# A change to a kernel

A Trainium2 kernel in Tile. Each change is traced through the code before it is run; then its result is given, and at the end why.

## The inputs

From the reference program:

~~~python
D_MODEL = 1024
BATCH = 1
SEQ = 1024
DEPTH = 2
GRID_W = 64
CTX_LEN = 256
HEAD_DIM = 64
ATTN_HEADS = 8
ATTN_KV_HEADS = 2
ATTN_GROUP = ATTN_HEADS // ATTN_KV_HEADS
ATTN_WIDTH = ATTN_HEADS * HEAD_DIM
KV_WIDTH = ATTN_KV_HEADS * HEAD_DIM
ATTN_SCALE = HEAD_DIM ** -0.5
Q_BLOCK = 128
ROPE_THETA = 10000.0
HYENA_WIDTH = 256
HYENA_ORDER = 2
SHORT_CONV = 3
FILTER_BANDS = 16
FILTER_EMB = 1 + 2 * FILTER_BANDS
FILTER_HIDDEN = 64
HYENA_TARGET = 1e-2
HYENA_FAST_DECAY_PCT = 0.3
HYENA_SLOW_DECAY_PCT = 1.5
HYENA_MIN_DECAY = math.log(HYENA_TARGET) / HYENA_SLOW_DECAY_PCT
HYENA_MAX_DECAY = math.log(HYENA_TARGET) / HYENA_FAST_DECAY_PCT
GLA_HEADS = 4
GLA_DK = 32
GLA_DV = 64
GLA_K_WIDTH = GLA_HEADS * GLA_DK
GLA_V_WIDTH = GLA_HEADS * GLA_DV
GLA_GATE_RANK = 16
GLA_GATE_TAU = 16.0
GLA_CHUNK = 64
MIX_WIDTH = ATTN_WIDTH + HYENA_WIDTH + GLA_V_WIDTH
FFN_HIDDEN = -(-8 * D_MODEL // (3 * 256)) * 256
N_MOD = 6
NORM_EPS = 1e-6
IN_WIDTH = sum(IN_SPLITS)
~~~

The reference program's inputs, by name, type and shape:

~~~text
x: float32 [1, 1024, 1024]
c: float32 [1, 1024]
ctx: float32 [1, 256, 1024]
c_ctx: float32 [1024]
ada_w: float32 [2, 1024, 6144]
ada_b: float32 [2, 6144]
norm1_g: float32 [2, 1024]
w_in: float32 [2, 1024, 2336]
q_norm_g: float32 [2, 64]
k_norm_g: float32 [2, 64]
hy_conv_w: float32 [2, 3, 768]
hy_conv_b: float32 [2, 768]
filt_w1: float32 [2, 33, 64]
filt_b1: float32 [2, 64]
filt_w2: float32 [2, 64, 64]
filt_b2: float32 [2, 64]
filt_w3: float32 [2, 64, 1024]
filt_freq: float32 [2, 64]
hy_bias: float32 [2, 2, 256]
gla_gate_w: float32 [2, 2, 16, 128]
gla_gate_b: float32 [2, 2, 128]
out_norm_g: float32 [2, 1024]
w_out: float32 [2, 1024, 1024]
norm2_g: float32 [2, 1024]
ffn_w1: float32 [2, 1024, 2816]
ffn_w3: float32 [2, 1024, 2816]
ffn_w2: float32 [2, 2816, 1024]
final_norm_g: float32 [1024]
~~~

## The kernel

This version passes the check below. Parts that the changes do not touch are left out, as marked.

~~~python
import math
from contextlib import ExitStack
import numpy as np
import concourse.bass as bass
import concourse.tile as tile
from concourse import mybir
F32 = mybir.dt.float32
F32R = mybir.dt.float32r
BF16 = mybir.dt.bfloat16
U32 = mybir.dt.uint32
AF = mybir.ActivationFunctionType
ALU = mybir.AluOpType
AX = mybir.AxisListType
P = 128
D = 1024
KC = D // P
NLAT, NCTX = 1024, 256
NTOK = NLAT + NCTX
BLK = [(0, 512), (512, 512), (1024, 256)]
DEPTH = 2
HID = 2816
NHC = HID // P
EPS = 1e-6
TWO_PI = 2.0 * math.pi
MAGIC = 1.5 * 2.0 ** 23
C_Q, C_K, C_V, C_HY, C_GQ, C_GK, C_GV, C_GR, C_GF = 0, 512, 640, 768, 1536, 1664, 1792, 2048, 2304
R_ADAB, R_N1, R_N2, R_CW, R_CB, R_HB, R_GB, R_ON, R_END = 0, 48, 56, 64, 82, 88, 92, 94, 102
def _round12(a):
    b = np.asarray(a, np.float32).view(np.uint32).astype(np.uint64)
    b = (b + 0x7FF + ((b >> 12) & 1)) & ~np.uint64(0xFFF)
    return b.astype(np.uint32).view(np.float32)
def _hilo(m):
    m = np.asarray(m, np.float64)
    hi = _round12(m.astype(np.float32))
    lo = _round12((m - hi).astype(np.float32))
    return hi, lo
def _pk(m):
    t, k = m.shape
    return np.stack([x.reshape(t // P, P, k).transpose(1, 0, 2).reshape(P, -1) for x in _hilo(m)])
# ... lines 40 to 55 left out
    def half(L):
        k, s = np.arange(L // 2), np.arange(L // 2)
        return np.cos(np.pi * (2 * k[None] + 1) * (2 * s[:, None] + 1) / (2 * L))
# ... lines 59 to 88 left out
OFF = {}
# ... lines 90 to 93 left out
DFT_W = _o
HYB = {1024: 6, 512: 4, 256: 8, "my": 6, "spec": 3, "t": 2}
class Builder:
    def __init__(self, tc, A, out, dbg=None):
        self.tc, self.nc, self.A, self.out = tc, tc.nc, A, out
        self.dbg = dbg or {}
        self.uid = 0
        self.epoch, self.sines = None, []
    def nm(self, s):
        self.uid += 1
        return f"{s}_{self.uid}"
    def dump(self, name, ap):
        if name in self.dbg:
            self.nc.sync.dma_start(out=self.dbg[name], in_=ap)
    def pool(self, name, bufs=1, **kw):
        return self.tc.tile_pool(name=self.nm(name), bufs=bufs, **kw)
    def t(self, pool, shape, dt, tag, bufs=None):
        kw = {} if bufs is None else {"bufs": bufs}
        return pool.tile(shape, dt, name=self.nm(tag), tag=tag, **kw)
    def ps(self, role=None):
        role = self.role if role is None else role
        if role is None:
            role = self.cyc[self.nps % len(self.cyc)]
            self.nps += 1
        banks = self.banks[role]
        self.turn[role] = (self.turn[role] + 1) % len(banks)
        return self.psum.tile([P, 512], F32, name=self.nm("ps"), tag=f"ps{banks[self.turn[role]]}", bufs=1)
    def roles(self, *banks):
        self.banks, self.turn = banks, [-1] * len(banks)
    def act_table(self, name):
        if self.epoch is not None:
            self.epoch.__exit__(None, None, None)
        ins = self.nc.scalar.preload_act_table_set(name)
        self.tc.keep_in_program_order(ins)
        for i in self.sines:
            self.tc.add_manual_dep(ins.ins, i.ins.name,
                                   mybir.DependencyInfo(mybir.DependencyClass.NoSync, mybir.DependencyReason.DATA), reason="sine")
        self.sines = []
        self.epoch = self.tc.issue_after(getattr(ins, "ins", ins))
        self.epoch.__enter__()
    def mm(self, out, w, x, start, stop, **kw):
        self.nc.tensor.matmul(out, w, x, start=start, stop=stop, **kw)
    def mm3(self, out, w, x, start, stop, **kw):
        self.mm(out, w[0], x[0], start, False, **kw)
        self.mm(out, w[0], x[1], False, False, **kw)
        self.mm(out, w[1], x[0], False, stop, **kw)
    def tr(self, out, in_, n=P):
        self.nc.tensor.transpose(out, in_, self.ident[:n, :n])
    def lo(self, eng, out, x, hi):
        eng.tensor_tensor(out=out, in0=x, in1=hi.bitcast(F32), op=ALU.subtract)
# ... lines 144 to 156 left out
    def setup(self, es):
# ... lines 158 to 160 left out
        self.psum = es.enter_context(tc.tile_pool(name="psum", bufs=8, space=bass.MemoryType.PSUM))
        self.const = es.enter_context(tc.tile_pool(name="const", bufs=1, side="right"))
        self.dram = es.enter_context(tc.tile_pool(name="dram", bufs=1, space=bass.MemoryType.DRAM))
# ... lines 164 to 199 left out
    def vectors(self, vp, silb, ahead):
        nc, A = self.nc, self.A
        for srcs in ((("c", None, 8), ("c_ctx", None, 8)),
# ... lines 203 to 227 left out
            for n, dst, cnt in srcs:
                if dst is not None:
                    o = ps[:, at[n]:at[n] + 2 * cnt].rearrange("p (l c) -> p l c", l=2)
                    nc.vector.tensor_scalar_mul(self.vecs[:, :, dst:dst + cnt], o, -0.5 if n == "out_norm_g" else 1.0)
    def ada_bias(self, l, part, c0, n):
        r = R_ADAB + part * 8 + c0 // P
        m = part * 8 + c0 // P
        return self.mod[l][:, m:m + n, :], self.vec[l][:, r:r + n].unsqueeze(2).to_broadcast([P, n, 2])
    def ada_raw(self, l, part, k, wp):
        raw = self.t(wp, [P, D], F32, "ada", 6)
        self.ada_last = self.nc.sync.dma_start(out=raw, in_=self.A["ada_w"][l, k * P:(k + 1) * P, part * D:(part + 1) * D])
        return raw
# ... lines 240 to 272 left out
        def finish():
            ps = self.ps(1)
            for w in range(2):
                self.mm(ps[64 * w:64 * w + 64], self.ones[:, :64], acc[w], True, True)
            rows = self.t(wp, [P, 512], F32, "nacc", 1)[:65]
            nc.scalar.copy(rows, ps[:65])
            ps = self.ps(1)[:, :4 * 65].rearrange("p (m r) -> p m r", m=4)
            for m in range(4):
                self.tr(ps[:, m], rows[:, m * P:(m + 1) * P], 65)
            out, bias = self.ada_bias(l, part, c0, 4)
            nc.vector.tensor_tensor(out=out, in0=ps[:, :, 0:65:64], in1=bias, op=ALU.add)
        return finish
    def norm_scale(self, l, which):
        nc = self.nc
        sc = self.mod[l][:, (1 if which == 1 else 4) * 8:(1 if which == 1 else 4) * 8 + 8, :]
        g = self.vec[l][:, (R_N1 if which == 1 else R_N2):(R_N1 if which == 1 else R_N2) + 8]
        a = self.t(self.const, [P, 8, 2], F32, f"nsc{l}{which}")
        nc.vector.tensor_scalar(out=a, in0=sc, scalar1=-0.5, scalar2=-0.5, op0=ALU.mult, op1=ALU.add)
        nc.vector.tensor_tensor(out=a, in0=a, in1=g.unsqueeze(2).to_broadcast([P, 8, 2]), op=ALU.mult)
        return a
# ... lines 293 to 308 left out
    def inv_rms(self, ps, m, tp):
        nc = self.nc
        r = self.t(tp, [P, 4], F32, "nrs", 3)[:, :m]
        nc.vector.tensor_scalar(out=r, in0=ps, scalar1=EPS, scalar2=None, op0=ALU.add)
        nc.gpsimd.tensor_tensor(out=r, in0=r, in1=self.mh[:, :m], op=ALU.pow)
        return r
    def spread(self, r, n, tp):
        dg = self.t(tp, [P, 4, P], F32, "nsq", 2)[:, :n // P]
        for j in range(n // P):
            self.nc.vector.tensor_scalar(out=dg[:, j], in0=self.ident, scalar1=r[:, j:j + 1], scalar2=-2.0, op0=ALU.mult, op1=ALU.mult)
        ps = self.ps(1)[:, :n]
        self.mm(ps, self.ones, dg.rearrange("p j t -> p (j t)"), True, True)
        return ps
# ... lines 322 to 335 left out
    def load_w(self, src, n=P, wp=None, raws=None, lo_eng=None):
        nc = self.nc
        raw = self.t(raws or self.wp, [P, KC, P], F32, "raw", 1)
        nc.sync.dma_start(out=raw[:, :, :n], in_=src.rearrange("(k p) c -> p k c", p=P))
        if wp:
            hl = self.t(wp, [P, 2, KC, P], F32R, "hl", 1)
        else:
            self.nhl = 1 - self.nhl
            hl = self.hl[:, self.nhl * 2048:self.nhl * 2048 + 2048].rearrange("p (s k c) -> p s k c", s=2, k=KC)
        self.split(raw[:, :, :n], hl[:, 0, :, :n], hl[:, 1, :, :n], lo_eng)
        return hl
    def split(self, raw, hi, lo, lo_eng=None):
        self.nc.scalar.copy(hi, raw)
        self.lo(lo_eng or self.nc.gpsimd, lo, raw, hi)
# ... lines 350 to 352 left out
        def load(tci):
            src = A["x"][0, tci * P:(tci + 1) * P] if tci < 8 else A["ctx"][0, (tci - 8) * P:(tci - 7) * P]
            x = self.t(xp, [P, D], F32, "x", 4)
            nc.sync.dma_start(out=x, in_=src)
            return x
# ... lines 358 to 416 left out
    def load_dft(self, hp):
        dft = self.t(hp, [P, 2, DFT_W], F32R, "dft", 1)
        for c0, c1 in ((0, OFF["n512"]), (OFF["n512"], DFT_W)):
            for s in range(2):
                self.nc.gpsimd.dma_start(out=dft[:, s, c0:c1], in_=self.A["c_dft"][s][:, c0:c1])
        return dft
    def filter_body(self, l, kinds, fp):
        nc, A = self.nc, self.A
        def pg():
            return self.t(fp, [P, 1024], F32, "pg", 4)
        X = self.t(fp, [P, NTOK], F32R, "X", 1)
# ... lines 428 to 434 left out
        def times(job):
            order, hf, kind, W1, W2 = job
            n, t0 = (NLAT, 0) if kind == "l" else (NCTX, NLAT)
            win = pg()
# ... lines 439 to 470 left out
        def spectra(job, levels):
            order, hf, kind = job[:3]
            dst, q = (self.sp_d[l] if kind == "l" else self.spc_d)[order, hf], 0
            rot = self.rot
            for group in self.groups(levels):
# ... lines 476 to 501 left out
        prev = None
        for order in range(2):
            W1 = self.t(fp, [P, 512], F32R, "W1", 1)
            W2 = self.t(fp, [64, 512], F32R, "W2", 1)
            wr = pg()[:, 0:512]
            for i in range(2):
                nc.sync.dma_start(out=wr[64 * i:64 * i + 64], in_=A["filt_w3"][l][:, order * 512:order * 512 + 512])
            nc.scalar.copy(W1, wr)
            self.lo(nc.vector, W2, wr[0:64], W1[0:64])
            for hf in range(2):
                for kind in kinds:
                    job = (order, hf, kind, W1, W2)
                    self.cyc = (0,)
                    levels = times(job)
                    if not prev:
                        dft = self.load_dft(fp)
                    self.cyc = (1,)
# ... lines 519 to 529 left out
        def ahead():
            yield next(x)
            for k in range(6):
                yield raws.append(self.ada_raw(0, 1, k, sp))
# ... lines 534 to 558 left out
    def phase1(self, l):
        nc, A = self.nc, self.A
        last = l == DEPTH - 1
        W = A["w_in"][l]
        with ExitStack() as es:
# ... lines 564 to 572 left out
            else:
                es.push(self.upc)
                for b, (o, n) in enumerate(BLK):
                    u.append(self.norm1_u[b])
                    if not (last and b == 2):
                        for k in range(KC):
                            nc.sync.dma_start(out=self.h_d[k][:, o:o + n], in_=self.h[b][:, k, :])
# ... lines 580 to 590 left out
            def fm(c0, blocks, evict, n=P, hl=None):
                hl = hl or self.load_w(W[:, c0:c0 + n], n)
                for b in blocks:
                    ps = self.ps()[:n, :BLK[b][1]]
                    for k in range(KC):
                        self.mm3(ps, (hl[:, 0, k, :n], hl[:, 1, k, :n]), (u[b][:, 0, k, :], u[b][:, 1, k, :]), k == 0, k == KC - 1)
                    evict(b, ps)
# ... lines 598 to 601 left out
            for m in range(6):
# ... lines 603 to 606 left out
                def ev(b, ps, x=x):
                    nc.scalar.copy(x[:, pos[b]:pos[b] + BLK[b][1]], ps)
                if l and m < 2:
                    hls.append((self.load_w(W[:, C_HY + m * P:C_HY + m * P + P]), ev))
                    if m == 0:
# ... lines 612 to 627 left out
                def evr(b, ps, g=g, e=e):
                    o, n = BLK[b]
                    gb = g[:, o:o + n]
                    self.log_sigmoid(e[:, o:o + n], gb, ps)
                    nc.scalar.activation(gb, gb, AF.Exp)
                    nc.vector.tensor_tensor(out=gb, in0=ps, in1=gb, op=ALU.mult)
# ... lines 634 to 637 left out
                def evqk(b, ps, x=x, scale=scale):
                    o, n = BLK[b]
                    nc.scalar.activation(x[:, o:o + n], ps, AF.Copy, scale=scale)
# ... lines 641 to 665 left out
    def convolved(self, m, x, tp, v, last):
        nc = self.nc
        y = self.t(tp, [P, NTOK], F32, "cy", 1)
        for s0, d0, n in ((0, 0, NLAT), (NLAT + 2, NLAT, NCTX))[:1 if last else 2]:
            yy = y[:, d0:d0 + n]
            nc.gpsimd.tensor_scalar(out=yy, in0=x[:, s0:s0 + n], scalar1=v[:, R_CW + m:R_CW + m + 1],
                                    scalar2=v[:, R_CB + m:R_CB + m + 1], op0=ALU.mult, op1=ALU.add)
            for tap in (1, 2):
                nc.vector.scalar_tensor_tensor(out=yy, in0=x[:, s0 + tap:s0 + tap + n],
                                               scalar=v[:, R_CW + tap * 6 + m:R_CW + tap * 6 + m + 1], in1=yy,
                                               op0=ALU.mult, op1=ALU.add)
            nc.sync.dma_start(out=self.hy_d[m][:, d0:d0 + n], in_=yy)
    def open_w(self):
        self.wpc = self.pool("wts", 1, reuse_waits="tile")
        self.wp = self.wpc.__enter__()
        self.hl = self.t(self.wp, [P, 2 * 2048], F32R, "hl", 1)
        self.nhl = 0
    def close_w(self):
        self.wpc.__exit__(None, None, None)
    def open_u0(self):
        self.u0p = self.pool("u0", 1, reuse_waits="tile")
        self.up0 = self.u0p.__enter__()
    def norm1(self, l, b, r, up):
        w = 0 if b < 2 else 1
        u = self.norm1_u[b] = self.t(up if b else self.up0, [P, 2, KC, BLK[b][1]], F32R, f"u{b}")
        self.norm_u(self.h[b], u, self.n1a[:, :, w], self.mod[l][:, 0:8, w], r, self.aux, (1, 3, 5, 7))
# ... lines 692 to 706 left out
    def tm(self, u, hl, n, tci):
        b, o = min(tci // 4, 2), (tci % 4) * P
        ps = self.ps()[:, :n]
        for k in range(KC):
            x = (u[b][:, 0, k, o:o + P], u[b][:, 1, k, o:o + P])
            self.mm(ps, x[0], hl[:, 0, k, :n], k == 0, False)
            self.mm(ps, x[0], hl[:, 1, k, :n], False, False)
            self.mm(ps, x[1], hl[:, 0, k, :n], False, k == KC - 1)
        return ps
    def log_sigmoid(self, e, out, ps, m=None, b=None):
        nc = self.nc
        nc.scalar.activation(e, ps, AF.Abs, bias=0.0 if b is None else b)
        nc.scalar.activation(e, e, AF.Exp, scale=-1.0)
        nc.scalar.activation(e, e, AF.Ln, bias=1.0)
        if b is None:
            nc.vector.scalar_tensor_tensor(out=out, in0=ps, scalar=0.0, in1=e, op0=ALU.min, op1=ALU.subtract)
        else:
            nc.vector.tensor_scalar(out=m, in0=ps, scalar1=b, scalar2=0.0, op0=ALU.add, op1=ALU.min)
            nc.vector.tensor_tensor(out=out, in0=m, in1=e, op=ALU.subtract)
    def gla_prep(self, l, last, gv, tp, u):
# ... lines 727 to 757 left out
        for d in range(2):
# ... lines 759 to 764 left out
            G = self.t(tp, [P, NTOK], F32, "t5", 3)
# ... lines 766 to 781 left out
            E = self.t(tp, [P, NTOK], F32, "t5", 3)
# ... lines 783 to 788 left out
    def qkv(self, l, last, W, tp, u):
# ... lines 790 to 825 left out
        def feature_major(xs, dst, c0):
            n = len(xs) * P
            ps = self.ps()[:, :n]
            for j, x in enumerate(xs):
                self.tr(ps[:, j * P:(j + 1) * P], x)
            f = self.t(tp, [P, 512], F32, "hf")[:, :n]
            nc.scalar.copy(f, ps)
            nc.scalar.dma_start(out=dst[:, c0 * P:c0 * P + n], in_=f)
        hl, n = self.load_tm([W[:, C_K:C_K + 256]])
        V = self.t(tp, [P, 10, P], F32, "V", 1)
# ... lines 836 to 856 left out
    def headnorm(self, tp, o, chunk, b0, n, l, v=None, gate=None, q=None):
        nc = self.nc
        y = self.t(tp, [P, 512], F32, "hyo")[:, :n]
        if gate is not None:
            nc.gpsimd.tensor_tensor(out=y, in0=o, in1=gate, op=ALU.mult)
        if v is None:
# ... lines 863 to 867 left out
        else:
            r = self.rsqrt(tp, v, n, "hr")
        nc.vector.scalar_tensor_tensor(out=y, in0=y if gate is not None else o, scalar=self.vec[l][:, R_ON + chunk:R_ON + chunk + 1], in1=r, op0=ALU.mult, op1=ALU.mult)
        (q or nc.sync).dma_start(out=self.y_d[chunk][:, b0:b0 + n], in_=y)
    def attn_kv(self, ap, kvh):
# ... lines 873 to 885 left out
    def attn_q(self, ap, h, ops, b):
# ... lines 887 to 895 left out
        Z = self.zt[self.nz % 4]
# ... lines 897 to 912 left out
    def attn_o(self, ap, ops, b, Q):
# ... lines 914 to 916 left out
        X = self.ps(2)[:, :n]
# ... lines 918 to 940 left out
    def attention(self, l, last, ap, np_):
# ... lines 942 to 945 left out
        def queries(i):
            if i >= len(jobs):
                return None
            kvh, pr, b = jobs[i]
            if kvh not in ops:
                ops[kvh] = self.attn_kv(ap, kvh)
            return [self.attn_q(ap, kvh * 4 + pr * 2 + j, ops[kvh], b) for j in range(2)]
        Q = queries(0)
        yield
        for i, (kvh, pr, b) in enumerate(jobs):
# ... lines 956 to 958 left out
            Q = nxt
# ... lines 960 to 971 left out
    def hyena(self, l, last, hp, np_, dp):
        nc = self.nc
        self.nmy = self.hyb["my"]
        def load(n, t0, hf):
            z = self.t(hp, [P, n], F32, f"sg{n}", self.hyb[n])
            nc.sync.dma_start(out=z, in_=self.hy_d[hf][:, t0:t0 + n])
            return z
# ... lines 979 to 981 left out
        def job(kind, n, t0, hf):
            z = zs.pop(0) if zs else load(n, t0, hf)
            for order in range(2):
                yield from self.hyena_conv(l, kind, n, t0, order, hf, z, dft, hp)
            for o in range(0, n, 512):
                m = min(512, n - o)
                self.headnorm(np_, z[:, o:o + m], 4 + hf, t0 + o, m, l)
        for kind, n, t0 in [("l", NLAT, 0)] + ([] if last else [("c", NCTX, NLAT)]):
            jobs = [job(kind, n, t0, hf) for hf in range(2)]
            while jobs:
                jobs = [j for j in jobs if next(j, self) is not self]
    def halves(self, s, L, tile):
        nc = self.nc
        d, c = tile(L), tile(L)
        nc.gpsimd.tensor_tensor(out=c, in0=s[:, 0:L], in1=s[:, L:2 * L], op=ALU.add)
        nc.vector.tensor_tensor(out=d, in0=s[:, 0:L], in1=s[:, L:2 * L], op=ALU.subtract)
        return d, c
    def fold(self, f, d, L, cyc):
        nc = self.nc
        h = L // 2
        a, b = d[:, 0:h], d[:, h:L]
        if cyc:
            nc.vector.tensor_tensor(out=f[:, 0:h], in0=a, in1=b[:, ::-1], op=ALU.add)
            nc.vector.tensor_tensor(out=f[:, h:L], in0=a, in1=b[:, ::-1], op=ALU.subtract)
        else:
            nc.vector.tensor_tensor(out=f[:, 0:h], in0=a, in1=b[:, ::-1], op=ALU.subtract)
            nc.vector.tensor_tensor(out=f[:, h:L], in0=a[:, ::-1], in1=b, op=ALU.add)
    def mat(self, dft, nm, i, c0, w, cols):
        o = OFF[nm] + i * w + c0
        return dft[:, 0, o:o + cols], dft[:, 1, o:o + cols]
    def groups(self, levels):
        return [[x] for x in levels[:-2]] + [levels[-2:]]
    def transform(self, group, dft, hp):
# ... lines 1015 to 1028 left out
        for c in range(0, len(chunks), 2):
# ... lines 1030 to 1040 left out
            yield [(L, k) for L, k, f in chunks[c:c + 2]], ps
    def hyena_conv(self, l, kind, n, t0, order, hf, z, dft, hp):
        nc = self.nc
        spec = (self.sp_d[l] if kind == "l" else self.spc_d)[order, hf]
        def sig(L):
            return self.t(hp, [P, L], F32, f"sg{L}", self.hyb[L])
# ... lines 1047 to 1120 left out
        xg = sig(n)
        nc.sync.dma_start(out=xg, in_=self.hy_d[2 + 2 * order + hf][:, t0:t0 + n])
        c = outs.pop()[1]
        while len(outs) > 1:
# ... lines 1125 to 1129 left out
        L, o = outs.pop()
        hb = self.vec[l][:, R_HB + order * 2 + hf:R_HB + order * 2 + hf + 1]
        nc.vector.tensor_tensor(out=o[:, :n], in0=o[:, :n], in1=c[:, :n], op=ALU.add)
        nc.vector.scalar_tensor_tensor(out=z, in0=z, scalar=hb, in1=o[:, :n], op0=ALU.mult, op1=ALU.add)
        nc.vector.tensor_tensor(out=z, in0=z, in1=xg, op=ALU.mult)
        yield
    def gla(self, l, last, gp, np_):
# ... lines 1137 to 1148 left out
        for d in range(2):
            order = [8, 9] + list(range(8)) if d == 0 else [9, 8] + list(range(7, -1, -1))
            S = None
            for i, c in enumerate(order):
                if S is not None:
                    b = self.gsc[:, d, order[i - 1]:order[i - 1] + 1]
                    nc.scalar.activation(st[d][:, c], S, AF.Copy, scale=b)
                if i == 9:
# ... lines 1157 to 1169 left out
                S = S2
# ... lines 1171 to 1182 left out
                hs = slice(32 * h, 32 * h + 32)
                ps = self.ps()
                for i in range(2):
                    for d in range(2):
                        x = slice((c0 + i) * P, (c0 + i + 1) * P)
                        self.mm(ps[:, (2 * i + d) * P:(2 * i + d + 1) * P], k[d][hs, x], q[d][hs, x], True, True)
                nc.vector.copy_predicated(a[h].rearrange("p i d t -> p (i d t)"), mk.rearrange("p i d t -> p (i d t)"), ps)
            jc = c0 % 4
            for pr in range(2):
                po = self.ps()
                for i in range(2):
                    c = c0 + i
                    o = po[:, i * P:(i + 1) * P]
                    ds = [d for d in range(2) if c != 8 + d]
                    for d in ds:
                        for j in range(2):
                            hs = slice(64 * pr + 32 * j, 64 * pr + 32 * j + 32)
                            self.mm(o[64 * j:64 * j + 64], st[d][hs, c], q[d][hs, c * P:(c + 1) * P], d == ds[0], False)
                    for d in range(2):
                        for j in range(2):
                            h = 2 * pr + j
                            self.mm(o[64 * j:64 * j + 64], v[:, c, h * 64:h * 64 + 64], a[h][:, i, d], False, d == 1)
                nc.scalar.copy(ot[:, pr, jc * P:(jc + 2) * P], po[:, :2 * P])
            if jc == 2 or c0 == 8:
                b0, n = (c0 - jc) * P, (jc + 2) * P
                for pr in range(2):
                    g = self.t(gp, [P, 512], F32, "gate", 2)[:, :n]
                    nc.sync.dma_start(out=g, in_=self.gr_d[pr][:, b0:b0 + n])
                    self.headnorm(np_, ot[:, pr, :n], 6 + pr, b0, n, l, gate=g, q=nc.gpsimd if c0 == (6 if last else 8) else None)
                ot = self.t(gp, [P, 2, 512], F32, "ot", 1)
                yield
    def phase2(self, l):
        last = l == DEPTH - 1
        with ExitStack() as es:
            ap = es.enter_context(self.pool("attn1", side="right", reuse_waits="tile"))
            npa = es.enter_context(self.pool("hna", 2, side="right", reuse_waits="tile"))
            self.role = 3
            self.hyb = HYB
            self.roles((0, 1, 2), (3, 4), (5,), (6, 7))
            with (self.pool("hn", 1, side="right", reuse_waits="tile") as np_, self.pool("dft", 1, reuse_waits="tile") as dp,
                  self.pool("hy", 1, reuse_waits="tile") as hp):
                self.hyena(l, last, hp, np_, dp)
            self.open_w()
            np_ = es.enter_context(self.pool("hng", 2, side="right", reuse_waits="tile"))
            with self.pool("gla", 1, reuse_waits="tile") as gp:
                for _ in self.gla(l, last, gp, np_):
                    pass
            self.role = None
            for _ in self.attention(l, last, ap, npa):
                pass
            self.role = None
        self.atp.__exit__(None, None, None)
        self.roles((6, 7, 0, 1, 2, 3), (4, 5))
        self.cyc = (0,)
    def phase34(self, l):
        nc, A = self.nc, self.A
        last = l == DEPTH - 1
        blks = [0, 1] if last else [0, 1, 2]
        self.open_u0()
        self.auxp = self.pool("aux", 1, side="right", reuse_waits="tile")
        aux = self.aux = self.auxp.__enter__()
        nc.gpsimd.memset(self.t(aux, [P, 16], F32, "even", 1), 0.0)
        self.hpool = self.pool("h", 1, side="right", reuse_waits="tile")
        hp = self.hpool.__enter__()
        h0c = self.pool("h0", 1, side="right", reuse_waits="tile")
        h0 = h0c.__enter__()
        self.h = [self.t(hp if b else h0, [P, KC, n], F32, f"h{b}") for b, (o, n) in enumerate(BLK)]
        u, r, fin, a = {}, {}, None, None
        ada = [(l, part, i) for part in (4, 3) for i in range(2)] if l == 0 else []
        def norm2(b, up):
            w, n = 0 if b < 2 else 1, BLK[b][1]
            u[b] = self.t(up, [P, 2, KC, n], F32R, f"u{b}")
            self.norm_u(self.h[b], u[b], a[:, :, w], self.mod[l][:, 24:32, w], self.spread(r[b], n, aux), aux, (1, 3, 5, 7))
        def ada_next():
            nonlocal fin
            if fin:
                fin()
            fin = self.ada_dve(*ada.pop(0), aux) if ada else None
        ys = {}
        def mixed(b, yp, yr):
            o, n = BLK[b]
            for k in range(KC):
                raw = self.t(yr, [P, 512], F32, "yr", 4)[:, :n]
                ld = nc.sync.dma_start(out=raw, in_=self.y_d[k][:, o:o + n])
                y = self.t(yp, [P, 2, n], F32R, f"y{b}", 8)
                self.split(raw, y[:, 0], y[:, 1], nc.vector)
                ys[b, k] = y
            with self.tc.issue_after(ld.ins):
                for k in range(KC):
                    nc.sync.dma_start(out=self.h[b][:, k, :], in_=self.h_d[k][:, o:o + n])
        with self.pool("y", reuse_waits="tile") as yr:
            mixed(0, yr, yr)
            for m in self.w_out(l, [0], ys, yr):
                if m in (1, 5):
                    ada_next()
            yc = self.pool("y1", reuse_waits="tile")
            yp = yc.__enter__()
            for b in blks[1:]:
                mixed(b, yp, yr)
            for m in self.w_out(l, blks[1:], ys, yr):
                if m == 0:
                    self.act_table("silu_and_others")
                if m < 3:
                    ada_next()
                if m == (0 if last else 3):
                    a = self.norm_scale(l, 2)
                    for k in range(KC):
                        r[0] = self.square(self.h[0], k, BLK[0][1], aux, r.get(0))
                    norm2(0, self.up0)
            yc.__exit__(None, None, None)
        nt = NLAT if last else NTOK
        usc = self.pool("us", 1, reuse_waits="tile")
        us = usc.__enter__()
        B = {n: self.t(us, [P, 2, 4, 512], F32R, n) for n in ("T3", "T4", "B22", "T1", "T2")}
        B["B11"], B["B21"] = u[0][:, :, 0:4], u[0][:, :, 4:8]
        if not last:
            ada = [(l, 5, i) for i in range(2)] + [(l + 1, p, i) for p in range(6) for i in range(2)]
        for k in range(KC):
            r[1] = self.square(self.h[1], k, 512, aux, r.get(1))
        h0c.__exit__(None, None, None)
        sums = self.norm_sums(B, a[:, :, 0], self.mod[l][:, 24:32, 0], self.spread(r[1], 512, aux), aux, us if last else None)
        def context():
            for k in range(KC):
                r[2] = self.square(self.h[2], k, NCTX, aux, r.get(2))
            norm2(2, us)
            return u[2]
        order = self.up(l, B, sums, None if last else context, aux, ada_next, not last)
        usc.__exit__(None, None, None)
        self.roles((6, 7, 0, 1, 2, 3), (4, 5))
        self.cyc = (0,)
        with ExitStack() as es:
            if not last:
                self.upc = self.pool("u", reuse_waits="tile")
                up = self.upc.__enter__()
            self.hpool = self.pool("h", 1, reuse_waits="tile")
            hp = self.hpool.__enter__()
            self.h = [self.t(hp, [P, KC, n], F32, f"h{b}") for b, (o, n) in enumerate(BLK)]
            wp = es.enter_context(self.pool("w4", 1, side="right", reuse_waits="tile"))
            gp = es.enter_context(self.pool("g", 2, side="right", reuse_waits="tile"))
            fp = es.enter_context(self.pool("fin", 2, side="right", reuse_waits="tile")) if last else None
            if last:
                self.fdg = self.t(fp, [P, KC, P], F32, "fdg", 1)
                for k in range(KC):
                    nc.gpsimd.tensor_scalar(out=self.fdg[:, k], in0=self.ident, scalar1=self.fng[:, k:k + 1], scalar2=0.0, op0=ALU.mult, op1=ALU.add)
            self.norm1_u, norm1 = {}, None
            w2s, gs = {}, {}
            def load(j):
                m = order[j // 2] + j % 2
                raw = self.t((self.wp, wp)[m % 2], [P, KC, P], F32, "raw", 1)
                nc.sync.dma_start(out=raw.rearrange("p a b -> p (a b)"), in_=A["ffn_w2"][l][m * P:(m + 1) * P, :])
                i = j % (4 if last else 3)
                x = (0, None, None, 1)[i] if last else (1, None, 0)[i]
                if x is None:
                    w2s[m] = self.t(wp, [P, 2, KC, P], F32R, "w2", 2 if last else 1)
                else:
                    w2s[m] = self.hl[:, x * 2048:x * 2048 + 2048].rearrange("p (s k c) -> p s k c", s=2, k=KC)
                self.split(raw, w2s[m][:, 0], w2s[m][:, 1])
                gs[m] = self.t(gp, [P, 2, nt], F32R, f"g{j % ng}", 1)
                hn = nt // 2
                for i in range(2):
                    graw = self.t(gp, [P, hn], F32, "graw", 4 if last else 3)
                    ld = nc.sync.dma_start(out=graw, in_=self.g_d[m][:, i * hn:(i + 1) * hn])
                    self.split(graw, gs[m][:, 0, i * hn:(i + 1) * hn], gs[m][:, 1, i * hn:(i + 1) * hn])
                return ld
            ng = 4 if last else 3
            for j in range(0, NHC, 2):
                p, end = order[j // 2], j == NHC - 2
                load(j)
                ld = load(j + 1)
                if j == 0:
                    with self.tc.issue_after(ld.ins):
                        for b in blks:
                            o, n = BLK[b]
                            for k in range(KC):
                                nc.sync.dma_start(out=self.h[b][:, k, :], in_=self.h_d[k][:, o:o + n])
                if end and not last:
                    self.n1a = self.norm_scale(l + 1, 1)
                rngs = [(b, 0, BLK[b][1]) for b in blks]
                if end and last:
                    rngs = [(0, 0, 512), (1, 0, 256), (1, 256, 256)]
                for b, s, n in rngs:
                    o = BLK[b][0] + s
                    w, r = 0 if b < 2 else 1, None
                    for k in range(KC):
                        if k == 2 and norm1:
                            self.norm1(l + 1, *norm1, up)
                            norm1 = None
                        ps = self.ps()[:, :n]
                        for m in (p, p + 1):
                            self.mm3(ps, (w2s[m][:, 0, k], w2s[m][:, 1, k]), (gs[m][:, 0, o:o + n], gs[m][:, 1, o:o + n]),
                                     m == p, m > p)
                        h = self.h[b][:, k, s:s + n]
                        nc.vector.scalar_tensor_tensor(out=h, in0=ps, scalar=self.mod[l][:, 40 + k, w:w + 1], in1=h,
                                                       op0=ALU.mult, op1=ALU.add)
                        if end:
                            r = self.square(self.h[b][:, :, s:s + n], k, n, aux, r)
                    if end and last:
                        self.finish(b, s, n, r, fp)
                    elif end:
                        norm1 = b, self.spread(r, n, aux)
                if not last and j < 14:
                    ada_next()
            if norm1:
                self.norm1(l + 1, *norm1, up)
        if last:
            self.hpool.__exit__(None, None, None)
            self.auxp.__exit__(None, None, None)
            self.u0p.__exit__(None, None, None)
            self.close_w()
    def norm_sums(self, B, scale, shift, r, tp, tp2):
        nc = self.nc
        def block(k):
            x = self.h[1][:, k, :]
            nc.vector.scalar_tensor_tensor(out=x, in0=x, scalar=scale[:, k:k + 1], in1=r, op0=ALU.mult, op1=ALU.mult)
            nc.scalar.activation(x, x, AF.Identity, bias=shift[:, k:k + 1])
            return x
        def put(name, k, x):
            self.split(x, B[name][:, 0, k], B[name][:, 1, k], nc.vector)
        def part(name, i, k):
            return B[name][:, i, k].bitcast(F32)
        t1, t2 = [], []
        for k in range(4):
            x = block(k)
            for i in range(2):
                nc.vector.tensor_tensor(out=x, in0=x, in1=part("B11", i, k), op=ALU.subtract)
            put("T1", k, x)
            t1.append(x)
        yield
        for k in range(4):
            x = block(k + 4)
            put("B22", k, x)
            t2.append(self.t(tp2, [P, 512], F32, f"T2f{k}", 1) if tp2 else x)
            nc.vector.tensor_tensor(out=t2[k], in0=x, in1=t1[k], op=ALU.subtract)
            put("T2", k, t2[k])
        yield
        for k in range(4):
            z = self.t(tp, [P, 512], F32, "acc", 2)
            nc.vector.tensor_tensor(out=z, in0=t2[k] if tp2 else part("T2", 0, k), in1=part("B11", 0, k), op=ALU.subtract)
            if not tp2:
                nc.vector.tensor_tensor(out=z, in0=z, in1=part("T2", 1, k), op=ALU.add)
            nc.vector.tensor_tensor(out=z, in0=z, in1=part("B11", 1, k), op=ALU.subtract)
            put("T3", k, z)
        yield
        for k in range(4):
            z = self.t(tp, [P, 512], F32, "acc", 2)
            nc.vector.tensor_tensor(out=z, in0=part("B21", 0, k), in1=t2[k] if tp2 else part("T2", 0, k), op=ALU.subtract)
            if not tp2:
                nc.vector.tensor_tensor(out=z, in0=z, in1=part("T2", 1, k), op=ALU.subtract)
            nc.vector.tensor_tensor(out=z, in0=z, in1=part("B21", 1, k), op=ALU.add)
            put("T4", k, z)
        yield
    def up(self, l, B, sums, context_tokens, aux, ada_next, nada):
        nc, A = self.nc, self.A
        self.roles((6,), (4, 5), (7,), (0,), (1,), (2,), (3,))
        self.cyc = (1,)
        bank = lambda w, x: self.ps({"a": (0, 4), "b": (2, 5), "d": (3, 6)}[x][w])
        wp = self.pool("pre", 1, side="right", reuse_waits="tile")
        wpc, wp = wp, wp.__enter__()
        extra, ahead, uc = 1, True, None
        nring = 0
        def ring():
            nonlocal nring
            i = nring % (4 + extra)
            nring += 1
            if i < 4:
                return self.hl[:, i * 1024:(i + 1) * 1024].rearrange("p (s k c) -> p s k c", s=2, k=4)
            return self.t(wp, [P, 2, 4, P], F32R, "hs", extra)
        def parts(a, eng=None):
            x = ring()
            self.split(a, x[:, 0], x[:, 1], eng)
            return x
        def tile(n=512, tag="c", bufs=6):
            return self.t(wp, [P, 512], F32, tag, 4 if ahead else bufs)[:, :n]
        def product(ps, a, b, start, more=False):
            for k in range(4):
                self.mm3(ps, (a[:, 0, k], a[:, 1, k]), (b[:, 0, k], b[:, 1, k]), start and k == 0, k == 3, skip_group_check=True)
        def store(m, b, g):
            o, n = BLK[b]
            nc.scalar.dma_start(out=self.g_d[m][:, o:o + n], in_=g)
        def gated(m, b, x, y):
            nc.scalar.activation(x, x, AF.Silu)
            nc.vector.tensor_tensor(out=x, in0=x, in1=y, op=ALU.mult)
            store(m, b, x)
        def load(p, halves=(0, 1)):
            W = []
            for src in (A["ffn_w1"], A["ffn_w3"]):
                x = {}
                for i in halves:
                    raw = self.t((self.wp, wp)[min(len(W) + i, 1)], [P, KC, P], F32, "raw", 1 if ahead or not len(W) + i else 3)
                    nc.sync.dma_start(out=raw, in_=src[l][:, (p + i) * P:(p + i + 1) * P].rearrange("(k p) c -> p k c", p=P))
                    x[("A11", "A21")[i]], x[("A12", "A22")[i]] = raw[:, 0:4], raw[:, 4:8]
                W.append(x)
            return W
        def first(p, W, hl, odd=0):
            a, m1, c = [], [], []
            for w in range(2):
                bk = bank(w, "b")
                hl[w]["A12"] = parts(W[w]["A12"])
                product(bk, hl[w]["A12"], B["B21"], True)
                hl[w]["A11"] = parts(W[w]["A11"])
                a.append(bank(w, "d" if odd else "a"))
                product(a[w], hl[w]["A11"], B["B11"], True)
                m1.append(tile())
                nc.scalar.copy(m1[w], a[w])
                c.append(tile() if ahead else m1[w])
                nc.vector.tensor_tensor(out=c[w], in0=bk, in1=m1[w], op=ALU.add)
                if ahead:
                    nc.scalar.dma_start(out=self.m_d[p // 2][w], in_=m1[w])
            gated(p, 0, *c)
            return a
        pre = list(range(0, 6, 2))
        for i, p in enumerate(pre):
            first(p, load(p, (0,)), [{}, {}], i % 2)
            if i < 2:
                next(sums)
        if context_tokens:
            uc = context_tokens()
        wpc.__exit__(None, None, None)
        self.hpool.__exit__(None, None, None)
        wpc = self.pool("up", 1, side="right", reuse_waits="tile")
        wp = wpc.__enter__()
        extra, ahead, nring = 2 if uc is not None else 3, False, 0
        places = {n: (k, b) for n, k, b in (("raw", [P, KC, P], 3), ("hs", [P, 2, 4, P], extra), ("c", [P, 512], 6), ("S", [P, 512], 4))}
        held = [self.t(wp, k, F32R if n == "hs" else F32, n, b) for n, (k, b) in places.items()]
        for x in held:
            nc.gpsimd.memset((x if len(x.shape) == 2 else x[:, 0] if len(x.shape) == 3 else x[:, 0, 0])[:, 0:2].bitcast(F32), 0.0)
        order = [*range(len(pre) * 2, NHC, 2), *pre]
        for p in order:
            W = load(p)
            eng = nc.vector if p == order[0] else None
            def summed(w, out, x, y, op):
                z = tile(512, "S", 4).rearrange("p (k c) -> p k c", k=4)
                nc.vector.tensor_tensor(out=z, in0=W[w][x], in1=W[w][y], op=op)
                W[w][out] = z
            d, s2, s5 = ([None, None] for _ in range(3))
            hl, m1 = [{}, {}], None
            if p not in pre:
                a = first(p, W, hl)
            else:
                m1 = [self.t(aux, [P, 512], F32, "s", 2) for _ in range(2)]
                for w in range(2):
                    nc.sync.dma_start(out=m1[w], in_=self.m_d[p // 2][w])
                a = [bank(0, "a"), bank(1, "a")]
            def context(m, x, y):
                if uc is None:
                    return
                ps = []
                for w in range(2):
                    ps.append(self.ps()[:, :NCTX])
                    for k in range(KC):
                        v = hl[w][x if k < 4 else y]
                        self.mm3(ps[w], (v[:, 0, k % 4], v[:, 1, k % 4]), (uc[:, 0, k], uc[:, 1, k]), k == 0, k == KC - 1)
                g = tile(NCTX)
                nc.scalar.activation(g, ps[0], AF.Silu)
                nc.vector.tensor_tensor(out=g, in0=ps[1], in1=g, op=ALU.mult)
                store(m, 2, g)
            if p in pre and uc is not None:
                for m, x in ((p, ("A11", "A12")), (p + 1, ("A21", "A22"))):
                    for w in range(2):
                        for n in x:
                            hl[w][n] = parts(W[w][n])
                    context(m, *x)
            elif p != order[0]:
                context(p, "A11", "A12")
            for w in range(2):
                summed(w, "S1", "A21", "A22", ALU.add)
                d[w] = bank(w, "d")
                product(d[w], parts(W[w]["S1"], eng), B["T1"], True)
                s5[w] = tile()
                nc.scalar.copy(s5[w], d[w])
                if m1:
                    nc.vector.tensor_tensor(out=s5[w], in0=s5[w], in1=m1[w], op=ALU.add)
            for w in range(2):
                summed(w, "S2", "S1", "A11", ALU.subtract)
                product(a[w], parts(W[w]["S2"], eng), B["T2"], bool(m1))
                s2[w] = tile()
                if m1:
                    nc.vector.tensor_tensor(out=s2[w], in0=a[w], in1=m1[w], op=ALU.add)
                else:
                    nc.scalar.copy(s2[w], a[w])
            next(sums, None)
            for w in range(2):
                summed(w, "S4", "A12", "S2", ALU.subtract)
                product(d[w], parts(W[w]["S4"], eng), B["B22"], False)
                nc.vector.tensor_tensor(out=s2[w], in0=d[w], in1=s2[w], op=ALU.add)
            gated(p, 1, s2[0], s2[1])
            next(sums, None)
            for w in range(2):
                summed(w, "S3", "A11", "A21", ALU.subtract)
                product(a[w], parts(W[w]["S3"], eng), B["T3"], False)
                nc.vector.tensor_tensor(out=s5[w], in0=a[w], in1=s5[w], op=ALU.add)
            gated(p + 1, 1, s5[0], s5[1])
            for w in range(2):
                hl[w]["A22"] = parts(W[w]["A22"])
                product(a[w], hl[w]["A22"], B["T4"], False)
            if m1:
                c = [tile(), tile()]
                for w in range(2):
                    nc.vector.tensor_tensor(out=c[w], in0=a[w], in1=m1[w], op=ALU.add)
                gated(p + 1, 0, *c)
            else:
                g = tile()
                nc.scalar.activation(g, a[0], AF.Silu)
                nc.vector.tensor_tensor(out=g, in0=a[1], in1=g, op=ALU.mult)
                store(p + 1, 0, g)
            if uc is not None and p == order[0]:
                for w in range(2):
                    for n in ("A12", "A11"):
                        hl[w][n] = parts(W[w][n])
                context(p, "A11", "A12")
                for w in range(2):
                    hl[w]["A22"] = parts(W[w]["A22"])
            if uc is not None and p not in pre:
                for w in range(2):
                    hl[w]["A21"] = parts(W[w]["A21"])
                context(p + 1, "A21", "A22")
            if nada and p != order[0] and p not in pre[1:]:
                ada_next()
        wpc.__exit__(None, None, None)
        return order
    def w_out(self, l, blks, ys, yp):
        nc = self.nc
        for m in range(8):
            hl = self.load_w(self.A["w_out"][l][:, m * P:(m + 1) * P], raws=yp if m % 2 else None)
            for b in blks:
                n, w = BLK[b][1], 0 if b < 2 else 1
                ps = self.ps()[:, :n]
                for k in range(KC):
                    self.mm3(ps, (hl[:, 0, k], hl[:, 1, k]), (ys[b, k][:, 0], ys[b, k][:, 1]), k == 0, k == KC - 1)
                h = self.h[b][:, m, :]
                nc.vector.scalar_tensor_tensor(out=h, in0=ps, scalar=self.mod[l][:, 16 + m, w:w + 1], in1=h,
                                               op0=ALU.mult, op1=ALU.add)
                nc.scalar.dma_start(out=self.h_d[m][:, BLK[b][0]:BLK[b][0] + n], in_=h)
            yield m
    def finish(self, b, s, n, r, tp):
        nc = self.nc
        o = BLK[b][0] + s
        for j in range(n // P):
            ot = self.t(tp, [P, D], F32, "ot")
            for g in range(2):
                ps = self.ps()
                for k in range(4):
                    self.mm(ps[:, k * P:(k + 1) * P], self.h[b][:, 4 * g + k, s + j * P:s + (j + 1) * P], self.fdg[:, 4 * g + k], True, True)
                if g:
                    nc.vector.tensor_scalar(out=ot[:, g * 512:(g + 1) * 512], in0=ps, scalar1=r[:, j:j + 1], scalar2=None, op0=ALU.mult)
                else:
                    nc.scalar.activation(ot[:, g * 512:(g + 1) * 512], ps, AF.Copy, scale=r[:, j:j + 1])
            nc.sync.dma_start(out=self.out[0, o + j * P:o + (j + 1) * P], in_=ot)
    def build(self):
        with ExitStack() as es:
            self.act_table("silu_and_others")
            self.setup(es)
            self.hpool = self.pool("h", 1, side="right")
            for l in range(DEPTH):
                self.phase1(l)
                self.phase2(l)
                self.phase34(l)
            self.epoch.__exit__(None, None, None)
_INS = ["x", "c", "ctx", "c_ctx", "ada_w", "ada_b", "norm1_g", "w_in", "q_norm_g", "k_norm_g", "hy_conv_w", "hy_conv_b",
        "filt_w1", "filt_b1", "filt_w2", "filt_b2", "filt_w3", "filt_freq", "hy_bias", "gla_gate_w", "gla_gate_b",
        "out_norm_g", "w_out", "norm2_g", "ffn_w1", "ffn_w3", "ffn_w2", "final_norm_g"]
def kernel(**inputs):
    import concourse.bacc as bacc
    from concourse.bass_utils import run_bass_kernel_spmd
    nc = bacc.Bacc("TRN2", target_bir_lowering=False, num_devices=1)
    arrays, A = {}, {}
    data = {n: np.ascontiguousarray(inputs[n]) for n in _INS}
    data.update({n: np.ascontiguousarray(a) for n, a in _consts().items()})
    for n, a in data.items():
        arrays[f"in_{n}"] = a
        A[n] = nc.dram_tensor(f"in_{n}", a.shape, mybir.dt.from_np(a.dtype), kind="ExternalInput").ap()
    out = nc.dram_tensor("out_0", (1, NLAT, D), F32, kind="ExternalOutput").ap()
    with tile.TileContext(nc, schedule_with_timeline_sim=True) as tc:
        Builder(tc, A, out).build()
    r = run_bass_kernel_spmd(nc, [arrays], core_ids=[0])
    return r.results[0]["out_0"]
~~~

## The check

Each version is built for the chip and then run in the instruction-level simulator with its race detector on. The run must end, and the outputs must be finite and agree with the reference within bounds. A version can fail by a data race, a semaphore race, a deadlock, NaN or inf, wrong values, a read of memory that it has not written, or a refusal by the build. The simulator fills memory that was never written with NaN and refuses most reads of bytes that still belong to an earlier tile. Tile gives a tile its slot at its first write; tiles of one tag take their slots in the order in which the code first writes them, while other ready work may be reordered; a deadlock over slots is found when the kernel is built.

## Change 1, to the kernel above

~~~diff
--- before.py
+++ after.py
@@ -1380,7 +1380,7 @@
                         self.finish(b, s, n, r, fp)
                     elif end:
                         norm1 = b, self.spread(r, n, aux)
-                if not last and j < 14:
+                if not last and j < 16:
                     ada_next()
             if norm1:
                 self.norm1(l + 1, *norm1, up)
@@ -1596,7 +1596,7 @@
                 for w in range(2):
                     hl[w]["A21"] = parts(W[w]["A21"])
                 context(p + 1, "A21", "A22")
-            if nada and p != order[0] and p not in pre[1:]:
+            if nada and p != order[0] and p not in pre:
                 ada_next()
         wpc.__exit__(None, None, None)
         return order
~~~

### Trace

1. Hunk 1, in the down loop of `phase34`: `if not last and j < 14:` becomes `j < 16`, so `ada_next()` also runs at j = 14. It touches `fin`, `ada`, tiles of `aux`, the two banks of `self.ps(1)` and `self.mod`. Hunk 2, in `up`: `p not in pre[1:]` becomes `p not in pre`, so the call after p = 0 goes. Same buffers, under the roles of `up`. No shape, tag or pool changes.

2. What one call does: `if fin: fin()`, then `fin = self.ada_dve(*ada.pop(0), aux) if ada else None`. A call finishes the previous item and starts the next, so N items need N+1 calls. An empty list is guarded by `if ada`.

3. The first list, for l = 0: `part in (4, 3)` by two halves is 4 items. Calls come at m = 1 and 5 of the first `w_out`, then m = 0, 1, 2 of the second: 5 calls. The fifth finishes the last item before `self.norm_scale(l, 2)` in the m == 3 step. The diff does not touch this.

4. The second list: `[(l, 5, i) ...]` is 2 items and `[(l + 1, p, i) ...]` is 12, so 14 items and 15 calls wanted. `pre` is [0, 2, 4], and `order` is 6, 8, ..., 20, 0, 2, 4. Old calls in `up`: p = 8 to 20 is 7, plus p = 0, giving 8. Old calls in the loop: j = 0 to 12 is 7. Total 15. New: 7 in `up`, and j = 0 to 14 is 8. Total 15 again. Nothing is left unfinished.

5. Does gate part 5 of layer 0 arrive before its reader? The first read is `scalar=self.mod[l][:, 40 + k, w:w + 1]` at j = 0. Item 0 starts at p = 8 and item 1 at p = 10; `fin` of item 1 runs at p = 12. Both are written in program order long before j = 0. Closed.

6. Layer 1: items 2 and 3 are part 0, items 4 and 5 part 1. Item 5 starts at p = 18 (call 6) and finishes at p = 20 (call 7). Item 6 is pending when `up` ends; j = 0 finishes it and starts item 7; j = 12 starts item 13; j = 14 finishes item 13 and sets `fin` to None. `self.norm_scale(l + 1, 1)` runs at j = 20 (`end`), and `norm1` reads part 0 later still. Parts 2 to 5 of layer 1 are complete before `phase1(1)`. Closed.

7. Could the pending item clash with `m1` of `aux`, tag "s" with two buffers, at p = 0, 2, 4? An item was already pending across all three: item 6 across p = 0 and item 7 across p = 2 and 4. Now item 6 is pending across all three. Items 6 and 7 differ only in the half. The body of `ada_dve` is left out, so any dependence on the half cannot be read; its tiles come from `aux`, which stays open until the end of the last layer.

8. PSUM at the new call: after `up`, `self.roles((6, 7, 0, 1, 2, 3), (4, 5))` and `self.cyc = (0,)`. The down products take banks 6, 7, 0 to 3; `finish` takes banks 4 and 5 through `self.ps(1)`. At j = 14 no `spread` result is live, since `spread` runs only under `end`. Both takings of `finish` are read inside it, by `nc.scalar.copy(rows, ps[:65])` and the add into `out`. No bank is held across calls.

9. In `up`, removing the call after p = 0 removes one `finish`, hence two takings of role 1. The other users there are `context` in pairs through `cyc = (1,)`, each read by `Silu` and the multiply. No later line counts on the removed turn, since tags, not positions, carry the dependence, and `roles` resets `turn`.

10. Does the later `finish` meet `norm_sums` or `square` on `aux` tiles? `sums` is drained by p = order[0], before any second-list call. `square` in the down loop runs only at j = 20, after the last `fin` at j = 14. Neither order is inverted. "nacc" with one buffer is written and read within each `finish`.

11. The last layer: `nada` is `not last` and the loop call has `not last`, so neither line acts there.

12. Weighing: the change moves one call from p = 0 to j = 14, the count stays 15, and each reader of `mod` follows its writer. The riskiest new access is `finish` at j = 14 on banks 4 and 5, closed by `self.roles((6, 7, 0, 1, 2, 3), (4, 5))` with `spread` only at `end`. The unseen body of `ada_dve` leaves a small doubt. The forecast is a pass.

Verdict before the run: it passes the check (chance of passing: 94 in 100).

### Result

The version passed the check. It also gave the right result on a Trainium2 chip.

## Why change 1 passed

A near version read memory that it had not written, or went out of bounds:

~~~text
RuntimeError: Attempt to read data for sbuf tensor mod1_12_80 (id: 17) accessed memory that's uninitialized
~~~

From that version to this one:

~~~diff
--- before.py
+++ after.py
@@ -1381,5 +1381,5 @@
                     elif end:
                         norm1 = b, self.spread(r, n, aux)
-                if not last and j < 14:
+                if not last and j < 16:
                     ada_next()
             if norm1:
~~~

The rule is the code's: `ada_next` finishes the item started by the call before it (`if fin: fin()`), so N items need N+1 calls. For `l == 0` the second list holds 2 + 12 = 14 items and wants 15 calls. Both versions carry the change of hunk 2, `p not in pre`, so `up` makes 7 calls (p = 8 to 20). The loop must supply the other 8, and `j < 16` does: j = 0, 2, ..., 14. The call at j = 14 finishes item 13, which is `(l + 1, 5, 1)`.

The near version kept `j < 14`: 7 + 7 = 14 calls. Its last call, at j = 12, finishes item 12 and starts item 13. `fin` is local to `phase34`, and the next layer starts it as `None`, so item 13's write `out=out` into `self.mod[1]` is never issued. The message names `mod1_12_80` as uninitialized, which fits. The reader is likely `scalar=self.mod[l][:, 40 + k, w:w + 1]` in layer 1, in the half of part 5 that item 13 covers; the message does not name it. In the earlier passing kernel the extra call at p = 0 made 8 + 7 = 15. The chip run of this version gave the right result.

The trace in hindsight. Step 4 decided it: 14 items, 15 calls wanted, 7 + 8 given; step 6 placed the last `fin` at j = 14. Both recount correctly. Step 9 is false in "The other users there are `context` in pairs": within `up`, `context_tokens()` calls `norm2(2, us)`, whose `self.spread` also takes `self.ps(1)`. It runs before the first second-list call, so the finding stands. Step 7's clause that `aux` "stays open until the end of the last layer" is not supported: each `phase34` opens its own `aux`, and the printed `self.auxp.__exit__(None, None, None)` under `if last:` closes the one of layer 1. The finding needs only that `phase34` for layer 0, as printed, does not close its `aux` before j = 14. Steps 7 to 10 rest on `ada_dve`, partly left out: the printed `finish` is read as its own. The result settles step 7's doubt about a dependence on the half, for this schedule.

To carry over. When calls of a helper that finishes the previous item and starts the next are moved between loops, recount all calls against items plus one, and check that the pending closure does not die with its scope before the last write.
